# A change to a kernel

A Trainium2 kernel in raw Bass. Each change is traced through the code before it is run; then its result is given, and at the end why.

## The inputs

From the reference program:

~~~python
D_MODEL = 1024
BATCH = 1
SEQ = 1024
DEPTH = 1
ATTN_HEADS = 16
ATTN_KV_HEADS = 4
ATTN_HEAD_DIM = 64
ATTN_GROUPS = ATTN_HEADS // ATTN_KV_HEADS
ATTN_WIDTH = ATTN_HEADS * ATTN_HEAD_DIM
ATTN_KV_WIDTH = ATTN_KV_HEADS * ATTN_HEAD_DIM
WINDOW = 128
ATTN_BLOCK = 128
MLSTM_HEADS = 8
MLSTM_QK_DIM = 64
MLSTM_V_DIM = 128
MLSTM_QK_WIDTH = MLSTM_HEADS * MLSTM_QK_DIM
MLSTM_V_WIDTH = MLSTM_HEADS * MLSTM_V_DIM
MLSTM_CHUNK = 64
CONV_WIDTH = 4
FORGET_BIAS_LO = 3.0
FORGET_BIAS_HI = 6.0
M_INIT = -1e30
RMS_EPS = 1e-6
SPLIT_SIZES = (ATTN_WIDTH, ATTN_KV_WIDTH, ATTN_KV_WIDTH, ATTN_WIDTH,
               MLSTM_QK_WIDTH, MLSTM_QK_WIDTH, MLSTM_V_WIDTH, MLSTM_HEADS, MLSTM_HEADS,
               MLSTM_V_WIDTH, MLSTM_V_WIDTH, D_MODEL, D_MODEL)
SPLIT_IDX = tuple(sum(SPLIT_SIZES[:i + 1]) for i in range(len(SPLIT_SIZES) - 1))
PROJ_WIDTH = sum(SPLIT_SIZES)
F_GATE_OFFSET = sum(SPLIT_SIZES[:8])
kernel_name = 'hybrid_swa_sink_mlstm_gated_merge'
def setup_inputs(seed: int = 0) -> dict:
    key = jax.random.key(seed)
    ks = jax.random.split(key, 12)
    nrm = jax.random.normal
    x = nrm(ks[0], (BATCH, SEQ, D_MODEL), jnp.float32)
    norm_w = 1.0 + 0.02 * nrm(ks[1], (DEPTH, D_MODEL), jnp.float32)
    w_in = nrm(ks[2], (DEPTH, D_MODEL, PROJ_WIDTH), jnp.float32) * (D_MODEL ** -0.5)
    b_in = 0.01 * nrm(ks[3], (DEPTH, PROJ_WIDTH), jnp.float32)
    b_in = b_in.at[:, F_GATE_OFFSET:F_GATE_OFFSET + MLSTM_HEADS].add(
        jnp.linspace(FORGET_BIAS_LO, FORGET_BIAS_HI, MLSTM_HEADS, dtype=jnp.float32))
    attn_sinks = 0.5 * nrm(ks[4], (DEPTH, ATTN_HEADS), jnp.float32)
    conv_w = nrm(ks[5], (DEPTH, CONV_WIDTH, 2 * MLSTM_QK_WIDTH), jnp.float32) * (CONV_WIDTH ** -0.5)
    conv_b = 0.01 * nrm(ks[6], (DEPTH, 2 * MLSTM_QK_WIDTH), jnp.float32)
    mlstm_norm_w = 1.0 + 0.02 * nrm(ks[7], (DEPTH, MLSTM_V_WIDTH), jnp.float32)
    w_branch_attn = nrm(ks[8], (DEPTH, ATTN_WIDTH, D_MODEL), jnp.float32) * (ATTN_WIDTH ** -0.5)
    w_branch_mlstm = nrm(ks[9], (DEPTH, MLSTM_V_WIDTH, D_MODEL), jnp.float32) * (MLSTM_V_WIDTH ** -0.5)
    w_out = nrm(ks[10], (DEPTH, D_MODEL, D_MODEL), jnp.float32) * (D_MODEL ** -0.5)
    final_norm_w = 1.0 + 0.02 * nrm(ks[11], (D_MODEL,), jnp.float32)
    return {'x': x, 'norm_w': norm_w, 'w_in': w_in, 'b_in': b_in, 'attn_sinks': attn_sinks,
            'conv_w': conv_w, 'conv_b': conv_b, 'mlstm_norm_w': mlstm_norm_w,
            'w_branch_attn': w_branch_attn, 'w_branch_mlstm': w_branch_mlstm,
            'w_out': w_out, 'final_norm_w': final_norm_w}
def setup_inputs(seed=0):
    import zlib
    import numpy as np
    out = dict(_drawn_inputs(seed))
    spreads = {}
    factors = {'norm_w': 6.757,
     'attn_sinks': 200.0,
     'conv_b': 64.0,
     'mlstm_norm_w': 110.849,
     'final_norm_w': 22.621}
    for name, (base, spread) in spreads.items():
        noise = np.random.default_rng([zlib.crc32(name.encode()), seed]).standard_normal(out[name].shape)
        drawn = base * np.exp(spread * noise) if base else spread * noise
        out[name] = __import__('jax').numpy.asarray(drawn.astype(out[name].dtype))
    for name, factor in factors.items():
        out[name] = (out[name] * factor).astype(out[name].dtype)
    return out
~~~

## The kernel

This version passes the check below. Parts that the changes do not touch are left out, as marked.

~~~python
import concourse.bass as bass
from concourse import mybir
from contextlib import ExitStack
F32 = mybir.dt.float32
F32R = mybir.dt.float32r
BF16 = mybir.dt.bfloat16
I8 = mybir.dt.int8
ALU = mybir.AluOpType
ACT = mybir.ActivationFunctionType
AXX = mybir.AxisListType.X
ds = bass.ds
P = 128
D = 1024
T = 1024
KT = D // P
NB = T // P
# ... lines 17 to 30 left out
TERMS = 3
MMS = 2 * KT * TERMS
KH = KT // 2
PRODUCT = KH * TERMS
# ... lines 35 to 37 left out
SPAIRS = WPAIRS + BPAIRS
SPLIT = 3
ROWS_OF = ((3, 4), (1, 2), (0, 5), (6, 7))
OPAIRS = NB // 2
# ... lines 42 to 51 left out
def until(eng, sem, value):
    if isinstance(value, int) and value <= 0:
        return
    eng.wait_ge(sem, value)
# ... lines 56 to 77 left out
def build(nc, x, norm_w, w_in, b_in, sinks, conv_w, conv_b, mnorm_w, wba, wbm, w_out, fnorm_w, out):
    ctx = ExitStack()
    with ctx:
# ... lines 81 to 200 left out
        rstd = sb("rstd", [P, 2 * NB])
# ... lines 202 to 219 left out
        ps = ctx.enter_context(nc.psum_tensor("ps", [P, 8, BANK], F32))
# ... lines 221 to 247 left out
        w_split = sem("w_split")
# ... lines 249 to 258 left out
        hT_hi_ready = sem("hT_hi_ready")
        hT_lo_ready = sem("hT_lo_ready")
# ... lines 261 to 277 left out
        sum_made = sem("sum_made")
# ... lines 279 to 358 left out
        first_w_hi = sem("first_w_hi")
        first_w_lo = sem("first_w_lo")
# ... lines 361 to 375 left out
        y_ready = sem("y_ready")
        y_out = [sem(f"y_out{s}") for s in range(2)]
# ... lines 378 to 394 left out
        def x_part(o, j, h):
            rows = x_more[:, j, :] if o else x_early[:] if j else ev[:, 0, :]
            return rows.rearrange("p (a n) -> p a n", a=4)[:, 2 * h:2 * h + 2, :]
        def roots(o, tiles):
            first = 0 if o % 2 else 4
            return rstd[:, first:first + tiles]
        def out_part(t, h, half):
            rows = out_rows[:, t, :].rearrange("p (a n) -> p a n", a=4)
            return rows[:, 2 * h:2 * h + 2, :] if half else rows
# ... lines 404 to 419 left out
        def product_bank(q, third):
            if third is None:
# ... lines 422 to 446 left out
        def _(sp):
# ... lines 448 to 458 left out
            for t, c in ((2, K0 + P), (3, V0), (4, V0 + P)):
                sp.wait_ge(w_split, t - 1)
                sp.dma_start(w_raw[slot(t)][:], w_cols[:, :, c:c + P]).then_inc(w_in_sem[slot(t)], 16)
            sp.wait_ge(w_split, 4)
# ... lines 463 to 470 left out
            sp.wait_ge(w_split, 5)
# ... lines 472 to 482 left out
            def pair_weights(i, n1, n2, first=False):
# ... lines 484 to 486 left out
                if first:
                    sp.wait_ge(sum_made, 1)
# ... lines 489 to 534 left out
            def branch_weights(a):
                n, (n1, n2) = WPAIRS + a, ROWS_OF[a]
                first, second = slice(n1 * P, (n1 + 1) * P), slice(n2 * P, (n2 + 1) * P)
                def lower_left():
                    sp.wait_ge(sum_made, 4 * n)
# ... lines 540 to 587 left out
            def weights(t0, tiles):
                cols = [c if isinstance(c, int) else sp.snap(c) for _, _, c in tiles]
                need = [n if isinstance(n, int) else sp.snap(n) for n in (t0 + j - 1 for j, _, _ in tiles)]
                for (j, src, _), c, n in zip(tiles, cols, need):
                    sp.wait_ge(w_split, n)
                    sp.sem_inc(passed, 1)
                    s = slot(BM + j)
                    sp.dma_start(w_raw[s][:], src[:, :, ds(c, P)]).then_inc(w_in_sem[s], 16)
            def output_weights(blocks):
                for half, dst in blocks:
                    first = BANK if dst in (f_o21, f_o22) else 0
                    sp.dma_start(dst[:], wo_rows[:, KH * half:KH * half + KH, first:first + BANK]).then_inc(wo_in, 16)
            sp.wait_ge(p4_done, SPAIRS)
            sp.wait_ge(p5_done, SPAIRS)
            sp.wait_ge(p3_done, SPAIRS)
            output_weights([(0, f_o11), (0, f_o21)])
            for i in range(1, KT // 2):
                weights(BM + 2 * i, [(0, wbm_cols, 2 * P * i)])
                if i == 1:
                    output_weights([(1, f_o22), (1, f_o12)])
                weights(BM + 2 * i, [(1, wbm_cols, P + 2 * P * i)])
            sp.dma_start(x_early[:], x_rows[:, 1, :]).then_inc(x_in[1], 16)
            sp.wait_ge(wo_stored, 16 * 6)
            sp.wait_ge(um_free, 1)
            for part in range(2):
                sp.dma_start(o22[part][:].bitcast(F32), scr_split[0, part]).then_inc(wo_again[0], 16)
            sp.wait_ge(merged_ready, KT - 1)
            sp.dma_start(ev[:, 0, :], x_rows[:, 0, :]).then_inc(x_in[0], 16)
            sp.wait_ge(um_free, 3)
            sp.dma_start(f_again[0][:], scr_s[0]).then_inc(wo_again[2], 16)
            for part in range(2):
                sp.dma_start(o_s3[part][:].bitcast(F32), scr_split[1, part]).then_inc(wo_again[1], 16)
            sp.wait_ge(tile_done, BO)
            sp.dma_start(f_again[1][:], scr_s[1]).then_inc(wo_again[3], 16)
            sp.wait_ge(tile_done, BO)
            for j in range(2):
                sp.dma_start(x_more[:, j, :], x_rows[:, 2 + j, :]).then_inc(x_in[2 + j], 16)
            sp.dma_start(fnw[:], fnorm_w.partition_broadcast(P)).then_inc(vectors_in, 16)
            stored = [0]
            def store_tiles(count):
                for t in range(stored[0], stored[0] + count):
                    sp.wait_ge(y_ready, t + 1)
                    sp.dma_start(out_part(t, 0, False), y_part(t // 2, t % 2, 0, False)).then_inc(y_out[t % 2], 16)
                stored[0] += count
            for o in range(1, OPAIRS):
                store_tiles((0, 1, 2, 3)[o])
                if o < OPAIRS - 1:
                    for j in range(2):
                        sp.wait_ge((c21_out, c22_out)[j], SPAIRS + o + 1)
                        sp.dma_start(x_more[:, j, :], x_rows[:, 2 * o + j + 2, :]).then_inc(x_in[2 * o + j + 2], 16)
            sp.wait_ge(res_root, OPAIRS + 1)
            sp.dma_start(out_part(NB - 2, 1, True), x_part(OPAIRS - 1, 0, 1)).then_inc(y_out[0], 16)
            sp.wait_ge(y_ready, NB - 1)
            sp.dma_start(out_part(NB - 2, 0, True), x_part(OPAIRS - 1, 0, 0)).then_inc(y_out[0], 16)
            sp.wait_ge(res_root, OPAIRS + 3)
            sp.dma_start(out_part(NB - 1, 1, True)[:, 0, :], x_part(OPAIRS - 1, 1, 1)[:, 0, :]).then_inc(y_out[1], 16)
            sp.wait_ge(y_ready, NB)
            sp.dma_start(out_part(NB - 1, 0, True), x_part(OPAIRS - 1, 1, 0)).then_inc(y_out[1], 16)
            for s in range(2):
                sp.wait_ge(y_out[s], 16 * (NB // 2 + 1 + s))
                sp.wait_ge(k_out[s], 16)
            sp.wait_ge(v_out, 16 * 2)
            sp.wait_ge(ga_out, 16 * KV)
            sp.wait_ge(gm_out, 16 * PAIRS)
        @block.gpsimd
        def _(pool):
            gate_raw = w_raw[GATES][:, :, 0:P // 2]
            nc.gpsimd.memset(sumsq[:], 0.0)
            nc.gpsimd.memset(gate_raw, 0.0).then_inc(gate_slot_clear, 1)
            def triangle(dst, inside, outside, base, free_step, chan):
                nc.gpsimd.memset(dst, inside)
                pool.drain()
                nc.gpsimd.affine_select(out=dst, in_=dst, compare_op=ALU.is_ge, fill=outside, base=base,
                                        pattern=[[free_step, P]], channel_multiplier=chan)
            nc.gpsimd.memset(ident[:], 0.0)
            nc.gpsimd.memset(zero_col[:], 0.0)
            nc.gpsimd.memset(neg_col[:], NEG)
            pool.drain()
            nc.gpsimd.affine_select(out=ident[:], in_=ident[:], compare_op=ALU.not_equal, fill=1.0, base=0,
                                    pattern=[[-1, P]], channel_multiplier=1).then_inc(consts_made, 1)
            triangle(from_prev[:], 1.0, 0.0, -1, 1, -1)
            triangle(cur_T[:], 1.0, 0.0, 0, 1, -1)
            triangle(prev_T[:], 1.0, 0.0, -1, -1, 1)
            triangle(causal[:], 0.0, NEG, 0, 1, -1)
            pool.drain()
            pool.sem_inc(consts_made, 1)
            def split(src, hi, lo):
                nc.gpsimd.tensor_tensor(hi, src, zero_col[:].to_broadcast(list(src.shape)), ALU.add)
                pool.drain()
                nc.gpsimd.tensor_tensor(lo, src, hi.bitcast(F32), ALU.subtract).then_inc(w_split, 1)
            def flat(a):
                return a.rearrange("p k n -> p (k n)")
            def split_tile(t, s):
                pool.wait_ge(w_in_sem[slot(t)], landed(t))
                split(flat(w_raw[slot(t)][:]), flat(w_hi[s][:]), flat(w_lo[s][:]))
            def add(dst, a, b, op=ALU.add):
                return nc.gpsimd.tensor_tensor(flat(dst), flat(a), flat(b), op)
            def low(raw_or_sum, ring_slot):
                hi, lo = ring_slot
                return nc.gpsimd.tensor_tensor(flat(lo[:]), flat(raw_or_sum[:]), flat(hi[:]).bitcast(F32), ALU.subtract)
            for n, (part, made) in enumerate(((slice(0, KH), first_w_lo), (slice(KH, KT), w_split))):
                pool.wait_ge(first_w_hi, n + 1)
                nc.gpsimd.tensor_tensor(flat(w_lo[0][:, part, :]), flat(w_raw[0][:, part, :]),
                                        flat(w_hi[0][:, part, :]).bitcast(F32), ALU.subtract).then_inc(made, 1)
            pool.wait_ge(w_in_sem[GATES], landed(GATES))
            split(gate_raw, w_hi[GATES][:, :, 0:P // 2], w_hi[GATES][:, :, P // 2:P])
            pool.wait_ge(x_norm, NB)
            split_tile(2, 2)
            pool.wait_ge(tile_done, 2)
            split_tile(3, 1)
            split_tile(4, 0)
            def first_sum(i):
# ... lines 700 to 702 left out
                add(t1[:], w12[:], w11[:], ALU.subtract).then_inc(sum_made, 1)
                pool.drain()
            def second_sum(i):
                pool.wait_ge(w22_in, 16 * i + 16)
                add(t2[:], w22[:], t1[:], ALU.subtract).then_inc(sum_made, 1)
            def third_sum():
                add(w12[:], w22[:], w12[:], ALU.subtract).then_inc(sum_made, 1)
            def fourth_sum(i):
                pool.wait_ge(w21_in, 16 * i + 16)
                add(t4[:], w21[:], t2[:], ALU.subtract).then_inc(sum_made, 1)
# ... lines 713 to 733 left out
            def sums(i, hook=None):
# ... lines 735 to 737 left out
                if hook is not None:
# ... lines 739 to 798 left out
            for j in range(2):
# ... lines 800 to 808 left out
                pool.wait_ge(first_w_hi, j + 3)
                nc.gpsimd.tensor_tensor(flat(w_lo[s][:]), flat(w_raw[s][:]), flat(w_hi[s][:]).bitcast(F32), ALU.subtract)\
                    .then_inc(w_split, 1)
# ... lines 812 to 821 left out
            def o_sum(dst, half_a, a, half_b, b, o, part):
                right = merged_part(half_b, o, b) if half_b is not None else b
                return sub(dst[:, part, :], merged_part(half_a, o, a)[:, part, :], right[:, part, :])
            every, early, late = slice(0, KH), slice(0, KH - 1), slice(KH - 1, KH)
            pool.wait_ge(merged_ready, KH)
            o_sum(o_t1, 0, 1, 0, 0, 0, every).then_inc(sum_made, 1)
            pool.wait_ge(w1_hi, SPAIRS + 1)
            sub(o_ring[0][1][:], merged_part(0, 0, 0), o_ring[0][0][:].bitcast(F32)).then_inc(w1_ready, 1)
            pool.wait_ge(merged_ready, KT - 1)
            pool.drain()
            o_sum(o_t2, 1, 1, None, o_t1, 0, early)
            o_sum(o_t3, 1, 1, 0, 1, 0, early)
            pool.drain()
            o_sum(o_t4, 1, 0, None, o_t2, 0, early)
            pool.wait_ge(merged_ready, KT)
            o_sum(o_t2, 1, 1, None, o_t1, 0, late).then_inc(sum_made, 1)
            o_sum(o_t3, 1, 1, 0, 1, 0, late).then_inc(sum_made, 1)
            pool.drain()
            o_sum(o_t4, 1, 0, None, o_t2, 0, late).then_inc(sum_made, 1)
            pool.wait_ge(w6_hi, SPAIRS + 1)
            sub(o_ring[1][1][:], o_t2[:], o_ring[1][0][:].bitcast(F32)).then_inc(w6_ready, 1)
            pool.wait_ge(merged_rest, 1)
            for o in range(1, OPAIRS):
                i = SPAIRS + o
                pool.wait_ge(w7_ready, i)
                o_sum(o_t3, 1, 1, 0, 1, o, every).then_inc(sum_made, 1)
                pool.wait_ge(w5_ready, i)
                o_sum(o_t1, 0, 1, 0, 0, o, every).then_inc(sum_made, 1)
                pool.drain()
                pool.wait_ge(w6_ready, i)
                o_sum(o_t2, 1, 1, None, o_t1, o, every).then_inc(sum_made, 1)
                pool.drain()
                pool.wait_ge(w4_ready, i)
                o_sum(o_t4, 1, 0, None, o_t2, o, every).then_inc(sum_made, 1)
                pool.wait_ge(w6_hi, i + 1)
                sub(o_ring[1][1][:], o_t2[:], o_ring[1][0][:].bitcast(F32)).then_inc(w6_ready, 1)
            def weighted(j, h):
                half = y_part(OPAIRS - 1, j, h)
                nc.gpsimd.tensor_tensor(half, half, fnw[:].rearrange("p (a n) -> p a n", a=4)[:, 2 * h:2 * h + 2, :], ALU.mult)\
                    .then_inc(sum_made, 1)
            pool.wait_ge(p4_done, SPAIRS + OPAIRS)
            pool.wait_ge(res_sumsq, 4 * OPAIRS - 3)
            weighted(0, 0)
            for j in range(2):
                pool.wait_ge(res_sumsq, 4 * OPAIRS - 2 + j)
                weighted(j, 1)
        @block.tensor
        def _(pe):
            W_SLOT = (0, 1, 2, 1, 0)
            def dense(t, s, lo, hi, gate=None, halves=False):
                for m in range(lo, hi):
                    b, r = divmod(m, KT * TERMS)
                    k, term = divmod(r, TERMS)
                    if m == 0 and t == 0:
                        pe.wait_ge(first_w_hi, 1)
                    if m == KH * TERMS and t == 0:
                        pe.wait_ge(first_w_hi, 2)
                    if m == 2 and t == 0:
                        pe.wait_ge(first_w_lo, 1)
                    if m == (KH * TERMS + 2 if t == 0 else 0):
                        until(pe, w_split, t + 1)
                        until(pe, tile_out, t - 1)
                    if gate is not None and term == 0 and (b == 0 or halves):
                        pe.wait_ge(gate, KT * b + k + 1)
                    w = (w_hi, w_hi, w_lo)[term][W_SLOT[t]]
                    h = H[b][k // KH][(0, 1, 0)[term]]
                    mm = nc.tensor.matmul(ps[:, 2 * s + b, :], w[:, k, :], h[:, k % KH, :],
                                          start=(r == 0), stop=(r == KT * TERMS - 1))
                if hi == MMS:
                    mm.then_inc(tile_done, 1)
            pe.wait_ge(consts_made, 1)
            for n in range(3 * KT):
                nc.tensor.transpose(ps[:, BANKS[0][-1], (n % 4) * P:(n % 4 + 1) * P], ident[:], ident[:])
            def turn(t, k):
                banks = BANKS[t // 4]
                mm = nc.tensor.transpose(ps[:, banks[k], (t % 4) * P:(t % 4 + 1) * P],
                                         xs[:, t, k * P:(k + 1) * P], ident[:])
                if t == (3 if t < 4 else 6 if k < FRESH else 7):
                    mm.then_inc(x_turned, 1)
            table = BANKS[0].index(X[3])
            def turn_tile(t, features):
                if t == NB - 1:
                    pe.wait_ge(x_root, X_LAST)
                else:
                    pe.wait_ge(x_norm, t + 1 if t < 4 else t + 2)
                for k in [k for k in range(features) if t >= 3 or k != table]:
                    if t == 3 and k == KH:
                        pe.wait_ge(x_norm, 5)
                    turn(t, k)
            turn_tile(0, KT)
            turn_tile(1, KT)
            pe.wait_ge(params_in, 16 * 6)
            nc.tensor.transpose(ps[:, X[3], 0:ROWS], param_rows[0:ROWS, :], ident[0:ROWS, 0:ROWS]).then_inc(params_T, 1)
            turn_tile(2, KT)
            pe.wait_ge(act_made, PARAMS_READY)
            for t in range(3):
                turn(t, table)
            turn_tile(3, KT)
            def gate_tile(b, lo, hi):
                if b == 0 and lo == 0:
                    pe.wait_ge(w_split, GATES + 1)
                for m in range(lo, hi):
                    k = m // 2
                    mm = nc.tensor.matmul(ps[:, 2 * slot(GATES) + b, :], w_hi[GATES][:, k, :],
                                          H[b][k // KH][m % 2][:, k % KH, :],
                                          start=(m == 0), stop=(m == 2 * KT - 1))
                if b == 1 and hi == 2 * KT:
                    mm.then_inc(tile_done, 1)
            dense(0, 0, 0, MMS // 2, gate=hT_lo_ready)
            pe.wait_ge(hT_lo_ready, KT)
            gate_tile(0, 0, 10)
            for t in (4, 5, 7, 6):
                turn_tile(t, FRESH)
            gate_tile(0, 10, 2 * KT)
            for k in range(FRESH, KT):
                pe.wait_ge(hT_lo_ready, KT + BANKS[1].index(BANKS[1][k]) + 1)
                for t in range(4, NB):
                    turn(t, k)
            pe.wait_ge(hT_lo_ready, KT + BANKS[1].index(1) + 1)
            dense(0, 0, MMS // 2, MMS, gate=hT_lo_ready, halves=True)
            gate_tile(1, 0, 2 * KT)
            for t in range(2, STD_TILES):
                dense(t, slot(t), 0, MMS)
            def turn_gates():
                pe.wait_ge(act_made, G_EXP)
                pe.wait_ge(v_ready, 1)
                nc.tensor.transpose(ps[:, X[0], 0:P], gates_1[:], ident[:])
                nc.tensor.transpose(ps[:, X[0], P:2 * P], gates_2[:], ident[:]).then_inc(v_turned, 1)
            def turn_attention_v(n):
                pe.wait_ge(tile_out, 4 + n)
                for c in range(NB):
                    mm = nc.tensor.transpose(ps[:, X[2 * n + c // 4], (c % 4) * P:(c % 4 + 1) * P],
                                             ev[:, n, c * P:(c + 1) * P], ident[:])
                mm.then_inc(v_turned, 1)
            pe.wait_ge(s_made, 1)
            turn_attention_v(0)
            def terms(bank, weights, tokens, lo, hi, late=None, columns=slice(0, BANK)):
                for m in range(lo, hi):
                    if late is not None and m == PRODUCT - TERMS:
                        late()
                    k, term = divmod(m, TERMS)
                    w = weights[(0, 0, 1)[term]]
                    h = tokens[(0, 1, 0)[term]]
                    mm = nc.tensor.matmul(ps[:, bank, columns], w[:, k, :], h[:, k, columns], start=(m == 0),
                                          stop=(m == PRODUCT - 1))
                return mm
            def product_1(i, lo, hi, third):
                if lo == 0:
                    pe.wait_ge(w1_ready, i + 1)
                    until(pe, c21_out, i)
                mm = terms(product_bank(0, third), ring0, h11, lo, hi)
                if hi == PRODUCT:
                    mm.then_inc(p1_done, 1)
            def product_6(i, lo, hi, third):
                if lo == 0:
                    pe.wait_ge(w6_ready, i + 1)
                    until(pe, c22_out, i)
                mm = terms(product_bank(1, third), ring1, s2, lo, hi)
                if hi == PRODUCT:
                    mm.then_inc(p6_done, 1)
            def product_2(i, lo, hi, third):
                if lo == 0:
                    pe.wait_ge(w2_ready, i + 1)
                    until(pe, c12_out, i)
# ... lines 986 to 988 left out
            def product_7(i, lo, hi, third):
                if lo == 0:
                    pe.wait_ge(w7_ready, i + 1)
                    if third is None:
                        until(pe, c_out, i)
# ... lines 994 to 998 left out
            def product_4(i, lo, hi, third):
                if lo == 0:
                    pe.wait_ge(w4_ready, i + 1)
                    pe.wait_ge(a_copied if third is None else b_out, i + 1)
# ... lines 1003 to 1005 left out
            def product_5(i, lo, hi, third):
                if lo == 0:
                    pe.wait_ge(w5_ready, i + 1)
                    pe.wait_ge(b_out if third is None else c11_out, i + 1)
# ... lines 1010 to 1012 left out
            def product_3(i, lo, hi, third):
                if lo == 0:
                    pe.wait_ge(w3_ready, i + 1)
                    pe.wait_ge(c11_out if third is None else c_out, i + 1)
# ... lines 1017 to 1116 left out
            def mlstm_step(p):
# ... lines 1118 to 1143 left out
                for c in range(NB + 1):
                    if c:
                        m = c - 1
                        pe.wait_ge(m_sT, 8 * p + c)
                        until(pe, m_state, 8 * p + m)
# ... lines 1149 to 1234 left out
            for a in range(BPAIRS):
                if a == 0:
                    first_branch_pair(WPAIRS)
                elif a == 1:
# ... lines 1239 to 1243 left out
            def branch(t, s, part, first=None, freed=False, highs=None):
                pe.wait_ge(w_split, t + 1)
                pe.wait_ge(tile_out, t - 1)
                for m in range(MMS):
                    if freed:
                        k, r = divmod(m, 2 * TERMS)
                        b, term = divmod(r, TERMS)
                        r = TERMS * k + term
                    else:
                        b, r = divmod(m, KT * TERMS)
                        k, term = divmod(r, TERMS)
                    starts, stops = r == 0, r == KT * TERMS - 1
                    if highs and m < 4 * KT:
                        b, r = divmod(m, 2 * KT)
                        k, term = r // 2, 2 * (r % 2)
                        starts, stops = r == 0, False
                        if term == 0 and b == 0:
                            highs(k)
                    elif highs:
                        b, k = divmod(m - 4 * KT, KT)
                        term = 1
                        starts, stops = False, k == KT - 1
                    if first and term == (1 if highs else 0) and b == 0:
                        first(k)
                    w = (w_hi, w_hi, w_lo)[term][s]
                    mm = nc.tensor.matmul(ps[:, 2 * s + b, :], w[:, k, :], part(k)[(0, 1, 0)[term]][:, token_half(b)],
                                          start=starts, stop=stops)
                    if freed and b == 1 and term == TERMS - 1 and k in (1, 3, 5):
# ... lines 1272 to 1288 left out
            def output_pair(o):
# ... lines 1290 to 1327 left out
                if o < OPAIRS - 1:
# ... lines 1329 to 1334 left out
            for o in range(OPAIRS):
                output_pair(o)
        @block.scalar
        def _(act):
# ... lines 1339 to 1343 left out
            def root(t):
                act.wait_ge(x_var, X_PLACE[t])
                A(rstd[:, t:t + 1], rstd[:, t:t + 1], ACT.Sqrt).then_inc(x_root, 1)
            def first_weights_high(part):
                A(w_hi[0][:, part, :], w_raw[0][:, part, :], ACT.Copy).then_inc(first_w_hi, 1)
            def high_parts(half):
                for k in range(KT):
# ... lines 1351 to 1353 left out
                    A(H[half][k // KH][0][:, k % KH, :], ps[:, BANKS[half][k], :], ACT.Copy,
                      scale=par[:, R_NORM + k:R_NORM + k + 1]).then_inc(hT_hi_ready, 1)
            act.wait_ge(gate_slot_clear, 1)
            A(rstd[:, 0:1], sumsq[:, 0:1], ACT.Sqrt)
# ... lines 1358 to 1381 left out
            A(xs[:, 7, :], xs[:, 7, :], ACT.Copy, scale=rstd[:, 7:8]).then_inc(x_root, 1)
# ... lines 1383 to 1385 left out
            def high_1(i):
                act.wait_ge(w11_in, 16 * i + 16)
                until(act, p4_done, i)
                high(ring0, w11).then_inc(w1_hi, 1)
            def high_2(i):
                act.wait_ge(w21_in, 16 * i + 16)
                until(act, p2_done, i)
                high(ring2, w21).then_inc(w2_hi, 1)
            def high_3(i):
                act.wait_ge(w22_in, 16 * i + 16)
                until(act, p3_done, i)
                high(ring4, w22).then_inc(w3_hi, 1)
            def high_4(i):
                act.wait_ge(sum_made, 4 * i + 4)
                act.wait_ge(p1_done, i + 1)
                high(ring0, t4).then_inc(w4_hi, 1)
            def high_5(i):
                act.wait_ge(sum_made, 4 * i + 1)
                act.wait_ge(p6_done, i + 1)
                high(ring1, t1).then_inc(w5_hi, 1)
            def high_6(i):
                act.wait_ge(sum_made, 4 * i + 2)
                until(act, p5_done, i)
                high(ring1, t2).then_inc(w6_hi, 1)
            def high_7(i):
                act.wait_ge(sum_made, 4 * i + 3)
                until(act, p7_done, i)
# ... lines 1413 to 1495 left out
            def attention_step(g):
# ... lines 1497 to 1523 left out
                def retire(position):
                    for q in range(done[0], position // PRODUCT):
                        if q < 7:
                            after_z(q)
                        elif q < 14:
# ... lines 1529 to 1532 left out
                def tanh_z(m):
                    j, h = m % 2, m // 2
                    if m < 2:
                        if m == 0:
                            act.drain()
                            act.wait_ge(c12_out, i0 + 1)
                            until(act, u_out, 16 * g)
                        until(act, z_used, 4 * g)
# ... lines 1541 to 1547 left out
                for n in range(NB + 3 if last else NB):
                    retire(attention_at(n, 0, last))
                    if 3 <= n < EARLY + 3:
                        m = n - 3
                        act.wait_ge(pv_done, NB * g + m + 1)
                        if m == 0:
                            until(act, early_used, g)
# ... lines 1555 to 1600 left out
            def mlstm_step(p):
# ... lines 1602 to 1642 left out
                def retire(position):
                    for q in range(done[0], position // PRODUCT):
                        if q < 7:
                            after_v(q)
                        elif q < 14:
                            after_mz(q - 7)
                        elif q < 21:
                            after_o(q - 14)
                        elif q < 28:
# ... lines 1652 to 1655 left out
                def tanh_z(m):
                    j, h = m % 2, m // 2
                    if m == 0:
                        act.drain()
                        act.wait_ge(c12_out, i0 + 2)
                        until(act, mz_used, 6 * p)
# ... lines 1662 to 1675 left out
                for gate in range(4):
                    A(tok_gate[:, :, gate, :], gate_T[:, gate, ds(2 * p, 2), :].rearrange("p h c -> p c h"), ACT.Copy,
                      scale=0.5 * MK ** -0.5 if gate == 1 else 1.0)
# ... lines 1679 to 1752 left out
            def head_roots(p):
                act.wait_ge(m_var, p + 1)
                A(rstd[:], rstd[:], ACT.Sqrt).then_inc(m_root, 1)
# ... lines 1756 to 1769 left out
            def first_high(t):
                s = slot(t)
                act.wait_ge(w_in_sem[s], landed(t))
                A(w_hi[s][:], w_raw[s][:], ACT.Copy).then_inc(first_w_hi, 1)
# ... lines 1774 to 1815 left out
            for n in range(KT):
                i, j = divmod(n, 2)
# ... lines 1818 to 1853 left out
            def sums_made(o, first_pair, later):
                act.wait_ge(sum_made, 4 * (SPAIRS + o) + (later if o else first_pair))
# ... lines 1856 to 1903 left out
            act.wait_ge(w_split, BO - 1)
# ... lines 1905 to 1915 left out
            for o in range(OPAIRS):
                last = o == OPAIRS - 1
# ... lines 1918 to 1946 left out
                if last:
                    act.wait_ge(res_var, OPAIRS)
                    A(rstd[:, 0:1], sumsq[:, 1:2], ACT.Sqrt, scale=1.0 / D, bias=rstd[:, 3:4]).then_inc(res_root, 1)
# ... lines 1950 to 1955 left out
                else:
                    act.wait_ge(res_var, OPAIRS + 1)
                    act.wait_ge(sum_made, 4 * (SPAIRS + OPAIRS) + 2)
                    c21 = y_part(o, 0, 1)
                    A(x_part(o, 0, 1), c21, ACT.Copy, scale=rstd[:, 0:1]).then_inc(res_root, 1)
                    for a in range(2):
                        act.wait_ge(c12_out, SPAIRS + OPAIRS + a)
                        A(squares[:, 2 * P * a:2 * P * a + 2 * P], y_part(o, 1, 0)[:, a, :], ACT.Square,
                          accum_out=sumsq[:, 2 + 2 * a:3 + 2 * a]).then_inc(res_sumsq, 1)
            act.wait_ge(res_var, OPAIRS + 2)
            act.wait_ge(res_sumsq, 4 * OPAIRS + 1)
            A(rstd[:, 1:2], sumsq[:, 4:5], ACT.Sqrt, scale=1.0 / D, bias=rstd[:, 2:3]).then_inc(res_root, 1)
            act.wait_ge(res_var, OPAIRS + 3)
            act.wait_ge(sum_made, 4 * (SPAIRS + OPAIRS) + 3)
            c22, last_half = y_part(OPAIRS - 1, 1, 1), x_part(OPAIRS - 1, 1, 1)
            for a in range(2):
                A(last_half[:, a, :], c22[:, a, :], ACT.Copy, scale=rstd[:, 1:2]).then_inc(res_root, 1)
            act.wait_ge(res_root, OPAIRS + 4)
            act.dma_start(out_part(NB - 1, 1, True)[:, 1, :], last_half[:, 1, :]).then_inc(y_out[1], 16)
        @block.vector
        def _(dve):
            V = nc.vector
            def variance(t):
# ... lines 1979 to 1982 left out
                V.tensor_scalar(rstd[:, t:t + 1], sumsq[:, t:t + 1], 1.0 / D, EPS, ALU.mult, ALU.add).then_inc(x_var, 1)
            def inverse_root(t):
                dve.wait_ge(x_root, X_PLACE[t])
                return V.reciprocal(rstd[:, t:t + 1], rstd[:, t:t + 1])
            def normalised(t):
                inverse_root(t)
                dve.drain()
                for part in (slice(0, BANK), slice(BANK, T)) if t == 3 else (slice(0, T),):
                    V.tensor_scalar(xs[:, t, part], xs[:, t, part], rstd[:, t:t + 1], None, ALU.mult).then_inc(x_norm, 1)
            def low_parts(half):
                for k in range(KT):
                    hi, lo = H[half][k // KH]
                    dve.wait_ge(hT_hi_ready, KT * half + k + 1)
                    V.scalar_tensor_tensor(lo[:, k % KH, :], ps[:, BANKS[half][k], :], par[:, R_NORM + k:R_NORM + k + 1],
                                           hi[:, k % KH, :].bitcast(F32), ALU.mult, ALU.subtract).then_inc(hT_lo_ready, 1)
# ... lines 1998 to 2003 left out
            V.scalar_tensor_tensor(ev[:, 1, :], xs[:, 7, :], 1.0, xs[:, 7, :], ALU.mult, ALU.mult, accum_out=sumsq[:, 7:8])
# ... lines 2005 to 2017 left out
            for k in range(KH, KT):
                ins = V.scalar_tensor_tensor(s1_f[:, k - KH, :], ps[:, BANKS[1][k], :], par[:, R_NORM + k:R_NORM + k + 1],
                                             f21[:, k - KH, :], ALU.mult, ALU.add)
# ... lines 2021 to 2041 left out
            V.tensor_tensor_scan(b_rc[:], ones_rc[:], logf_rc[:], 0.0, ALU.mult, ALU.add).then_inc(g_scan, 1)
# ... lines 2043 to 2045 left out
            V.tensor_scalar(sink_tab[:].rearrange("p (g r j) -> p g j r", r=2, j=2),
                            sink_raw[:].rearrange("p (g j r) -> p g j r", r=2, j=2), -1.0, None, ALU.mult)
# ... lines 2048 to 2055 left out
            def copy_v(n):
                dve.wait_ge(v_turned, n + 1)
                for b in range(2):
                    ins = V.tensor_scalar(v_stage[n][:, :, 4 * b:4 * b + 4, :].rearrange("p r c d -> p c r d"),
                                          ps[:, X[2 * n + b], :].rearrange("p (c r d) -> p c r d", r=2, d=HD), 0.5, None,
                                          ALU.mult)
# ... lines 2062 to 2067 left out
            def biased(dst, bank, row, other):
                if row is None:
                    return V.tensor_tensor(dst, ps[:, bank, :], other, ALU.add)
                return V.scalar_tensor_tensor(dst, ps[:, bank, :], par[:, ds(row, 1)], other, ALU.add, ALU.add)
            def c11(i, row, part, third):
# ... lines 2073 to 2086 left out
            def c12(i, row, part, third):
                dve.wait_ge(p3_done, i + 1)
                biased(part(1, 0), product_bank(6, third), row, part(1, 0)).then_inc(c12_out, 1)
            def after(q, i, rows, part, third=None):
                if q == 1:
                    b_part(i, part, third)
                if q == 2:
                    c11(i, rows[0], part, third)
# ... lines 2095 to 2100 left out
                if q == 6:
                    c12(i, rows[1], part, third)
# ... lines 2103 to 2110 left out
            def attention_step(g):
# ... lines 2112 to 2133 left out
                def retire(position):
                    for q in range(done[0], position // PRODUCT):
                        if q < 7:
                            after_z(q)
                        elif q < 14:
# ... lines 2139 to 2142 left out
                def combine(n):
# ... lines 2144 to 2157 left out
                    V.scalar_tensor_tensor(neg_max[:], row_max[:], -HD ** -0.5, sink, ALU.mult, ALU.min)
# ... lines 2159 to 2166 left out
                def select(n):
# ... lines 2168 to 2171 left out
                    ins = V.tensor_tensor(pT_cur[:], src, cur_T[:].unsqueeze(1).to_broadcast([P, GR, P]), ALU.mult)
                    if n:
                        ins = V.tensor_tensor(pT_prev[:], src, prev_T[:].unsqueeze(1).to_broadcast([P, GR, P]), ALU.mult)
                    ins.then_inc(pT_ready, 1)
                def silu(m):
                    j, h = m % 2, m // 2
                    dve.wait_ge(z_tanh, 4 * g + m + 1)
                    V.scalar_tensor_tensor(z_part[:, j, :] if h else z_dest(j, h), z_part[:, j, :], 1.0, z_dest(j, h),
                                           ALU.add, ALU.mult).then_inc(z_used, 1)
                def gate(m):
# ... lines 2182 to 2186 left out
                    return V.tensor_tensor(z_m, pv_both, z_m, ALU.mult)
                last = final(g, KV)
                for n in range(NB + 3 if last else NB):
# ... lines 2190 to 2192 left out
                    if n >= EARLY + 3 or n < 3 and later(g):
                        gate(n - 3).then_inc(attn_gated, 1)
# ... lines 2195 to 2203 left out
                    if n == 4:
# ... lines 2205 to 2208 left out
                        V.tensor_tensor(silu_z[:, :, 0:EARLY * P], u_early[:], silu_z[:, :, 0:EARLY * P], ALU.mult)\
# ... lines 2210 to 2222 left out
            def mlstm_step(p):
# ... lines 2224 to 2258 left out
                def retire(position):
                    for q in range(done[0], position // PRODUCT):
                        if q < 7:
                            after_v(q)
                        elif q < 14:
                            after_mz(q - 7)
                        elif q < 21:
                            after_o(q - 14)
                        elif q < 28:
# ... lines 2268 to 2271 left out
                def taps(j, dst, lo=1, hi=4):
                    for n in range(lo, hi):
# ... lines 2274 to 2276 left out
                        ins = V.scalar_tensor_tensor(dst[:], raw[:, j, 3 - n:T + 3 - n], w, dst[:], ALU.mult, ALU.add)
# ... lines 2278 to 2286 left out
                V.scalar_tensor_tensor(mq_T[:], conv_tanh[:], 1.0, conv_q[:], ALU.add, ALU.mult).then_inc(m_qk, 1)
# ... lines 2288 to 2293 left out
                V.scalar_tensor_tensor(mk_T[:], conv_tanh[:], 1.0, mk_T[:], ALU.add, ALU.mult)
# ... lines 2295 to 2302 left out
                def silu_z_part(m):
                    j, h = m % 2, m // 2
                    dve.wait_ge(mz_tanh, 4 * p + m + 1)
                    V.scalar_tensor_tensor(mz_dest(j, h), mz_part[:], 1.0, mz_dest(j, h), ALU.add, ALU.mult)\
# ... lines 2307 to 2322 left out
                def advance(c):
# ... lines 2324 to 2328 left out
                    if c < NB - 1:
# ... lines 2330 to 2332 left out
                        else:
                            V.scalar_tensor_tensor(state[:], state[:], pair_decay[:, c:c + 1], first, ALU.mult, ALU.add)
# ... lines 2335 to 2340 left out
                def denominators(c):
                    dve.drain()
                    d = v1[:, c, :, MV]
                    V.scalar_tensor_tensor(den[:], d, -1.0, d, ALU.mult, ALU.max)
# ... lines 2345 to 2348 left out
                for c in range(NB + 1):
# ... lines 2350 to 2352 left out
                    if c < NB:
                        dve.wait_ge(m_decay, 8 * p + c + 1)
                        dve.wait_ge(m_scores, 8 * p + c + 1)
                        for j in range(2):
                            V.scalar_tensor_tensor(dmat[:, j, :], ps[:, X[j], 0:P], 0.25 * MK ** -0.5,
                                                   dmat[:, j, :], ALU.mult, ALU.mult)
                        for j in range(2):
                            ins = V.tensor_scalar(k_w[:, j, :], ps[:, X[1], P + MK * j:P + MK * (j + 1)],
                                                  tok_gate[:, c, 2, j:j + 1], 0.5, ALU.mult, ALU.mult)
# ... lines 2362 to 2377 left out
                V.tensor_scalar(rstd[:], sumsq[:], 1.0 / MV, EPS, ALU.mult, ALU.add).then_inc(m_var, 1)
# ... lines 2379 to 2387 left out
            def normalised_h(p, low_made=None):
                dve.wait_ge(m_root, p + 1)
                V.reciprocal(rstd[:], rstd[:])
                dve.drain()
                V.tensor_tensor(rstd[:], rstd[:], den_inv[:].rearrange("p c j -> p (c j)"), ALU.mult)
                dve.drain()
                hv = v1[:].rearrange("p c j n -> p (c j) n")[:, :, 0:MV]
                if low_made is not None:
                    dve.wait_ge(low_made, WPAIRS + 2)
                V.tensor_tensor(hv, hv, rstd[:].unsqueeze(2).to_broadcast([P, 2 * NB, MV]), ALU.mult).then_inc(m_h, 1)
            def gated_h(p):
                dve.drain()
                dve.wait_ge(m_h_turned, p + 1)
                for j in range(2):
                    for b in range(2):
                        ins = V.scalar_tensor_tensor(mz_dest(j, b), ps[:, X[2 * j + b], :], pair_norm[:, j:j + 1],
                                                     mz_dest(j, b), ALU.mult, ALU.mult)
                ins.then_inc(mu_ready, 1)
            def gated_z(p, j):
                dve.wait_ge(o_tanh, 2 * p + j + 1)
                V.scalar_tensor_tensor(mz[:, j, :], raw[:, j, 3:], 1.0, mz[:, j, :], ALU.add, ALU.mult)\
# ... lines 2409 to 2416 left out
            def gated_a(a, j):
                n = ROWS_OF[a][j]
                dve.wait_ge(gate_tanh, 2 * a + j + 1)
                V.scalar_tensor_tensor(merged[:, n, :], ev[:, j, :], 1.0, merged[:, n, :], ALU.add, ALU.mult)\
# ... lines 2421 to 2424 left out
            for a in range(BPAIRS):
                i, last = WPAIRS + a, a == BPAIRS - 1
                for q in range(7):
# ... lines 2428 to 2433 left out
                    elif q in (1, 2):
# ... lines 2435 to 2450 left out
            for n in range(KT):
                i, j = divmod(n, 2)
# ... lines 2453 to 2474 left out
                def gated(part):
                    ins = V.scalar_tensor_tensor(ev[:, j, part], ev[:, j, part], 1.0, dense_ps(BM + j)[:, part],
                                                 ALU.add, ALU.mult)
# ... lines 2478 to 2505 left out
            def half_of(bank, dst, src):
                return V.scalar_tensor_tensor(dst, o_bank(bank), 0.5, src, ALU.mult, ALU.add)
            def variances(o, tiles):
                halves = sumsq[:, 0:2 * tiles].rearrange("p (j h) -> p j h", h=2)
                dve.wait_ge(res_sumsq, 4 * o + 2 * tiles)
                r = roots(o, tiles)
                V.tensor_tensor(r, halves[:, :, 0], halves[:, :, 1], ALU.add)
                dve.drain()
                V.tensor_scalar(r, r, 1.0 / D, EPS, ALU.mult, ALU.add).then_inc(res_var, 1)
# ... lines 2515 to 2518 left out
            def scaled(o, j):
                y = y_part(o, j, 0, False)
                V.scalar_tensor_tensor(y, y, roots(o, 2)[:, j:j + 1], fnw[:].rearrange("p (a n) -> p a n", a=4),
                                       ALU.mult, ALU.mult).then_inc(y_ready, 1)
# ... lines 2523 to 2526 left out
            def o_head(o):
                dve.wait_ge(x_in[2 * o], 16 * 2)
                dve.wait_ge(a_copied, SPAIRS + o + 1)
                half_of(O_BANKS[o % 2][0], y_part(o, 0, 0), x_part(o, 0, 0))
                o_low_4(o)
            o_head(0)
            for o in range(OPAIRS):
                i = SPAIRS + o
                bank_a, bank_b, bank_c, bank_d = O_BANKS[o % 2]
                last = o == OPAIRS - 1
                c11, c21, c12, c22 = y_part(o, 0, 0), y_part(o, 0, 1), y_part(o, 1, 0), y_part(o, 1, 1)
# ... lines 2538 to 2543 left out
                half_of(bank_b, c12, c12).then_inc(b_out, 1)
# ... lines 2545 to 2551 left out
                half_of(bank_c, c11, c11).then_inc(c11_out, 1)
# ... lines 2553 to 2560 left out
                    inverse_roots(o - 1, 2)
                    if o > 1:
                        scaled(o - 2, 1)
                    scaled(o - 1, 0)
                    if last:
                        scaled(o - 1, 1)
                dve.wait_ge(p4_done, i + 1)
                half_of(bank_a, c21, x_part(o, 0, 1))
                if o and not last:
                    o_low_1(o + 1)
                if last:
                    dve.wait_ge(res_sumsq, 4 * o + 1)
                    V.tensor_scalar(rstd[:, 3:4], sumsq[:, 0:1], 1.0 / D, EPS, ALU.mult, ALU.add).then_inc(res_var, 1)
                dve.drain()
                dve.wait_ge(p7_done, i + 1)
                half_of(bank_d, c22, c12)
                dve.drain()
                V.tensor_tensor(c21, c21, c22, ALU.add).then_inc(c21_out, 1)
                dve.drain()
                if o == 0:
                    o_head(1)
                dve.wait_ge(x_in[2 * o + 1], 16 * 2)
                V.tensor_tensor(c22, c22, x_part(o, 1, 1), ALU.add)
                V.tensor_tensor(c12, c12, x_part(o, 1, 0), ALU.add)
                if not last:
                    o_low_7(o + 1)
                dve.drain()
                dve.wait_ge(p5_done, i + 1)
                half_of(bank_b, c22, c22).then_inc(c22_out, 1)
                if last:
                    dve.wait_ge(res_root, OPAIRS)
                    V.reciprocal(rstd[:, 0:1], rstd[:, 0:1]).then_inc(res_var, 1)
                half_of(bank_b, c12, c12)
                dve.drain()
                if not last:
                    dve.wait_ge(p3_done, i + 1)
                    half_of(bank_c, c12, c12).then_inc(c12_out, 1)
                else:
                    for a in range(2):
                        dve.wait_ge(p3_done, i + 1 + a)
                        V.scalar_tensor_tensor(c12[:, a, :], ps[:, (bank_c, bank_a)[a], 2 * P * a:2 * P * a + 2 * P], 0.5,
                                               c12[:, a, :], ALU.mult, ALU.add).then_inc(c12_out, 1)
                        if a == 0:
                            dve.wait_ge(res_sumsq, 4 * OPAIRS - 1)
                            V.tensor_scalar(rstd[:, 2:3], sumsq[:, 3:4], 1.0 / D, EPS, ALU.mult, ALU.add)
                if not last:
                    o_low_3(o + 1)
            fnw_2 = fnw[:].rearrange("p (a n) -> p a n", a=4)[:, 0:2, :]
            c11, c12 = y_part(OPAIRS - 1, 0, 0), y_part(OPAIRS - 1, 1, 0)
            dve.drain()
            dve.wait_ge(res_sumsq, 4 * OPAIRS)
            V.scalar_tensor_tensor(rstd[:, 2:3], sumsq[:, 2:3], 1.0 / D, rstd[:, 2:3], ALU.mult, ALU.add).then_inc(res_var, 1)
            dve.wait_ge(sum_made, 4 * (SPAIRS + OPAIRS) + 1)
            V.tensor_scalar(x_part(OPAIRS - 1, 0, 0), c11, rstd[:, 0:1], None, ALU.mult).then_inc(y_ready, 1)
            dve.wait_ge(res_root, OPAIRS + 2)
            V.reciprocal(rstd[:, 1:2], rstd[:, 1:2]).then_inc(res_var, 1)
            dve.drain()
            V.scalar_tensor_tensor(x_part(OPAIRS - 1, 1, 0), c12, rstd[:, 1:2], fnw_2, ALU.mult, ALU.mult).then_inc(y_ready, 1)
def kernel(x, norm_w, w_in, b_in, attn_sinks, conv_w, conv_b, mlstm_norm_w, w_branch_attn, w_branch_mlstm,
           w_out, final_norm_w):
    import numpy as np
    import concourse.bacc as bacc
    from concourse.bass_utils import run_bass_kernel_spmd
    ins = {"x": x[0], "norm_w": norm_w[0], "w_in": w_in[0], "b_in": b_in[0], "attn_sinks": attn_sinks[0],
           "conv_w": conv_w[0], "conv_b": conv_b[0], "mlstm_norm_w": mlstm_norm_w[0],
           "w_branch_attn": w_branch_attn[0], "w_branch_mlstm": w_branch_mlstm[0], "w_out": w_out[0],
           "final_norm_w": final_norm_w}
    nc = bacc.Bacc("TRN2", target_bir_lowering=False, num_devices=1)
    arrays, args = {}, []
    for name, a in ins.items():
        a = np.ascontiguousarray(a)
        arrays[f"in_{name}"] = a
        args.append(nc.dram_tensor(f"in_{name}", a.shape, mybir.dt.from_np(a.dtype), kind="ExternalInput").ap())
    args.append(nc.dram_tensor("out", (T, D), F32, kind="ExternalOutput").ap())
    build(nc, *args)
    r = run_bass_kernel_spmd(nc, [arrays], core_ids=[0])
    return r.results[0]["out"].reshape(1, T, D)
~~~

## The check

Each version is built for the chip and then run in the instruction-level simulator with its race detector on. The run must end, and the outputs must be finite and agree with the reference within bounds. A version can fail by a data race, a semaphore race, a deadlock, NaN or inf, wrong values, a read of memory that it has not written, or a refusal by the build. The simulator fills memory that was never written with NaN and refuses most reads of bytes that still belong to an earlier tile.

## Change 1, to the kernel above

~~~diff
--- before.py
+++ after.py
@@ -868,20 +868,28 @@
         @block.tensor
         def _(pe):
             W_SLOT = (0, 1, 2, 1, 0)
+            FIRST_ORDER = [(0, 0), (0, 2)]
+            for k in range(1, KT):
+                FIRST_ORDER += [(k, 0), (k - 1, 1), (k, 2)]
+            FIRST_ORDER += [(KT - 1, 1)]
             def dense(t, s, lo, hi, gate=None, halves=False):
                 for m in range(lo, hi):
                     b, r = divmod(m, KT * TERMS)
-                    k, term = divmod(r, TERMS)
-                    if m == 0 and t == 0:
-                        pe.wait_ge(first_w_hi, 1)
-                    if m == KH * TERMS and t == 0:
-                        pe.wait_ge(first_w_hi, 2)
-                    if m == 2 and t == 0:
-                        pe.wait_ge(first_w_lo, 1)
-                    if m == (KH * TERMS + 2 if t == 0 else 0):
+                    k, term = FIRST_ORDER[r] if t == 0 and b == 0 else divmod(r, TERMS)
+                    if t == 0 and b == 0:
+                        if term == 0:
+                            pe.wait_ge(first_w_hi, k // KH + 1)
+                            pe.wait_ge(hT_hi_ready, k + 1)
+                        elif term == 1:
+                            pe.wait_ge(gate, k + 1)
+                        elif k == 0:
+                            pe.wait_ge(first_w_lo, 1)
+                        elif k == KH:
+                            until(pe, w_split, 1)
+                    elif m == 0:
                         until(pe, w_split, t + 1)
                         until(pe, tile_out, t - 1)
-                    if gate is not None and term == 0 and (b == 0 or halves):
+                    if halves and term == 0:
                         pe.wait_ge(gate, KT * b + k + 1)
                     w = (w_hi, w_hi, w_lo)[term][W_SLOT[t]]
                     h = H[b][k // KH][(0, 1, 0)[term]]
@@ -929,10 +937,10 @@
                     mm.then_inc(tile_done, 1)
             dense(0, 0, 0, MMS // 2, gate=hT_lo_ready)
             pe.wait_ge(hT_lo_ready, KT)
-            gate_tile(0, 0, 10)
+            gate_tile(0, 0, 12)
             for t in (4, 5, 7, 6):
                 turn_tile(t, FRESH)
-            gate_tile(0, 10, 2 * KT)
+            gate_tile(0, 12, 2 * KT)
             for k in range(FRESH, KT):
                 pe.wait_ge(hT_lo_ready, KT + BANKS[1].index(BANKS[1][k]) + 1)
                 for t in range(4, NB):
~~~

### Trace

1. The diff, hunk by hunk.
   - Hunk 1a adds `FIRST_ORDER`, a Python list of (k, term) pairs.
   - Hunk 1b makes `dense` take (k, term) from it for t == 0, b == 0. This permutes the matmuls into `ps[:, 0, :]`, with operands `w_hi[0]`, `w_lo[0]` and `H[0]`.
   - Hunk 1c replaces the waits. Term 0 waits on `first_w_hi` and `hT_hi_ready`, term 1 on `gate` (`hT_lo_ready`), and term 2 on `first_w_lo` or `w_split`. Other tiles keep the m == 0 waits.
   - Hunk 1d restricts the old per-k gate to `halves`.
   - Hunk 2 moves the split point of `gate_tile(0, ...)` from 10 to 12.

2. Does `FIRST_ORDER` name every product once? It opens with (0,0), (0,2). Then k = 1 adds (1,0), (0,1), (1,2); k = 4 adds (4,0), (3,1), (4,2); k = 7 adds (7,0), (6,1), (7,2). The last entry is (7,1). The length is 2 + 7·3 + 1 = 24 = `KT * TERMS`. Every k appears with terms 0, 1 and 2. `start=(r == 0)` falls on (0,0) and `stop=(r == 23)` on (7,1). The accumulation group is complete, and only the order of additions changes.

3. Are the weight operands written before they are read?
   - Term 0 with k = 0..3 waits `first_w_hi` 1, and with k = 4..7 waits 2. ACT increments it after each part's copy.
   - Term 1 reads `w_hi[0]` for a k whose term 0 came earlier on the same queue, so that wait covers it.
   - Term 2 at k = 0 waits `first_w_lo` 1. At k = 4 it waits `w_split` 1, which Pool increments after the second half of `w_lo[0]`. The next `w_split` increment comes from the gates' split later in Pool's stream, so value 1 means that half.
   
   Every weight read is covered.

4. Are the H operands covered? Terms 0 and 2 read `H[0][k // KH][0]`, the high part. ACT writes it with `.then_inc(hT_hi_ready, 1)` once per k, and term 0 waits k + 1; term 2 of that k follows. Term 1 reads the low part and waits `hT_lo_ready` k + 1. DVE's `low_parts` increments that after each low part. The reads of H are therefore ordered.

5. What did the old gate order besides H? The removed line was `if gate is not None and term == 0 and (b == 0 or halves): pe.wait_ge(gate, KT * b + k + 1)`. At m = 0 it required `hT_lo_ready >= 1` before the first write of `ps[:, 0, :]`. Now m = 0 requires only `first_w_hi >= 1` and `hT_hi_ready >= 1`. So the question is whether bank 0 still holds something DVE has to read.

6. The contents of bank 0. `turn(t, k)` writes `ps[:, BANKS[0][k], (t % 4) * P:(t % 4 + 1) * P]` for t = 0..3. Four tiles fill 4·128 = 512 fp32 columns, one whole 2 KiB bank per feature. There are KT = 8 features. `turn_tile(0, KT)` and `turn_tile(1, KT)` place all but the `table` feature before any consumer can run, because `x_turned` fires only at t == 3. Two features sharing a bank would overwrite each other at the same columns, so the eight features need eight distinct banks. PSUM has eight, as the Trainium skill's page on PSUM states. Bank 0 is therefore one of `BANKS[0]`.

7. Which feature has bank 0? The definition of `BANKS` is left out. In the old code, the m = 0 write followed `hT_lo_ready >= 1`, the completion of the low part of k = 0, and no other printed PE wait covers a higher count. That write was safe in the passing kernel, which fits `BANKS[0][0] == 0`. With a later index the exposure would only grow, since DVE would read bank 0 later still.

8. The two sides, with values.
   - ACT copies `ps[:, BANKS[0][0], :]` into `H[0][0][0][:, 0, :]`, and `hT_hi_ready` becomes 1.
   - DVE in `low_parts(0)` at k = 0 has `dve.wait_ge(hT_hi_ready, KT * half + k + 1)`, which is 1. It then executes `V.scalar_tensor_tensor(lo[:, 0, :], ps[:, BANKS[half][k], :], ...)`, reading all 512 columns of the bank.
   - PE at m = 0 has `pe.wait_ge(hT_hi_ready, k + 1)`, also 1. It then writes `ps[:, 0, :]` with start set, over 512 columns.
   
   Both are released by the same increment.

9. Does something else hold PE behind DVE's read? The first wait on `hT_lo_ready` in this tile is now at r = 3, entry (0,1), after (0,0), (0,2) and (1,0) have all been issued into bank 0. `first_w_hi` 1 comes from ACT's copy of raw weights and `first_w_lo` from Pool's subtraction; neither printed body waits on `hT_lo_ready`. Where ACT calls `first_weights_high` is left out. PE's earlier waits, such as `x_norm` and `act_made`, concern transposes and parameters, which precede the low part. The low part itself needs `hT_hi_ready` 1, so it cannot have completed before that increment. No printed line closes the gap.

10. What the overlap means. The Trainium skill's PSUM page says a TensorE write and a VectorE access to one bank and quadrant at once is a collision that the hardware does not arbitrate. The bytes here are the very same, so it is also a plain write-after-read race. If PE wins, the low part of k = 0 is formed from products instead of x.

11. The remaining places.
    - The second half of tile 0 runs with b = 1, `halves=True`: term 0 still waits `KT * b + k + 1`, and m is never 0. `w_split` 1 was already awaited in the first half.
    - Tiles t >= 2 still wait `w_split` t + 1 and `tile_out` t - 1 at m == 0.
    - `gate_tile(0, 0, 12)` reads k = 0..5 of `H[0]` after `hT_lo_ready` KT, and (12, 16) finishes k = 6, 7. Nothing is lost or repeated.

12. Can it hang? ACT's high part needs only its input; DVE's low part needs ACT. PE waits on increasing values of both, and no printed ACT or DVE line before them needs a matmul of tile 0. No cycle appears.

13. Ranking. The list, the operand waits and the gate split hold. The fault is the first matmul into bank 0, no longer ordered after DVE's low-part read of that bank. It is unordered on every schedule, so the race detector should report it before any value is compared. The forecast is a data race on PSUM bank 0 between PE and DVE.

Verdict before the run: it fails with a data race (chance of passing: 5 in 100).

### Result

The version failed with a data race.

~~~text
PsumBankConflict: PSUM bank conflict (core 0): PE WRITE(ps) and the earlier DVE READ(ps) both use PSUM bank 0, partitions 0-31, and nothing orders them: the earlier instruction is DVE instruction #14 and engine PE is only synchronized with DVE instructions through #13.
Prior Instruction I-8822 : DVE TensorScalarPtr wait:S[hT_hi_ready]>=1 out=[dt.float32r@h11_lo_50_set:[[2048, 128], [1, 512]]] in=[dt.float32@ps_set:[[4096, 128], [1, 512]], dt.float32@par_187_set+68:[[124, 128], [1, 1]], dt.float32@h11_hi_49_set:[[2048, 128], [1, 512]]] op0=AluOpType.mult reverse0=False op1=AluOpType.subtract reverse1=False apply_transpose=False is_tensor_scalar_addr=False is_scalar_tensor_tensor=True is_tensor_tensor_scan=False negate_second_output=False  update:S[hT_lo_ready]++1
Current Instruction I-1337 :  PE Matmult wait:S[hT_hi_ready]>=1 out=[dt.float32@ps_set:[[4096, 128], [1, 512]]] in=[dt.float32r@h11_hi_49_set:[[2048, 128], [1, 512]], dt.float32r@w_hi0_120_set:[[1024, 128], [1, 128]]] start_tensor_calc=True stop_tensor_calc=False tile_size=(128, 128) tile_position=(0, 0) 
~~~

## Trying a fix

Step 8 found it: the DVE read of bank 0 and the PE Matmult both wait `hT_hi_ready`>=1, and PE knows DVE only through #13, not #14. The first matmul must wait for #14's `hT_lo_ready` increment; other products may keep their new waits.

~~~diff
--- before.py
+++ after.py
@@ -880,5 +880,5 @@
                         if term == 0:
                             pe.wait_ge(first_w_hi, k // KH + 1)
-                            pe.wait_ge(hT_hi_ready, k + 1)
+                            pe.wait_ge(hT_hi_ready if k else gate, k + 1)
                         elif term == 1:
                             pe.wait_ge(gate, k + 1)
~~~

With k == 0 PE waits `hT_lo_ready`>=1, the completion of DVE's read of bank 0; that read itself followed `hT_hi_ready`>=1, so the high part is covered too. For k >= 1 the permuted order and high-part waits remain. No cycle arises, since the low part needs no matmul. The remaining risk is a second fault in the reordered waits, hidden by the first; all their operand counts match, so it weighs little. Chance of passing: 93 in 100.

The patched version passed the check.

The run confirms that waiting for `hT_lo_ready` 1 before the first matmul into bank 0 is enough for the check; the patched version was not run on a chip. The patch cures the fault. It gives up only the overlap of the products (0, 0), (0, 2) and (1, 0) with the low part of k = 0. The permuted order, the high-part waits for k = 1 to 7 and the gate split at 12 stay.

## Why change 1 failed

The rule comes from the checker's message: accesses by two engines to one PSUM bank in the same partitions (here 0-31 are named) must be ordered. Before the change, `pe.wait_ge(gate, KT * b + k + 1)` asked at m = 0 for the completion of DVE's read, and so guarded the bank as well as the operand.

The result could be wrong on a chip too (not run), if the write and the read overlap: the Trainium skill's PSUM page says colliding reads return wrong data. A matmul ahead of the read also overwrites the value the low part needs.

The trace in hindsight. The forecast was right, and by the real cause. Steps 5 and 8 decided it, and they hold. Recounted: 2 + 7·3 + 1 = 24 entries, r = 3 is (0, 1), and the gate tile's 12 to 16 covers k = 6 and 7.

Step 7 inferred `BANKS[0][0]` to be 0 without its definition; the message settles it, since the DVE read after `hT_hi_ready` 1 is in bank 0. Step 9 left open where ACT calls `first_weights_high`; the message confirms that nothing there orders PE behind the read. The failing run stopped at the conflict and so did not test step 12; the patched version ran to its end, with a stricter wait in place of the failing version's `hT_hi_ready` 1 at m = 0.

To carry over. When a matmul's wait is moved from a late producer to an earlier one, check whether the old wait also kept the output bank from being overwritten while another engine still read its previous contents.
